# A change to a kernel

A Trainium2 kernel in raw Bass. Each change is traced through the code before it is run; then its result is given, and at the end why.

## The inputs

From the reference program:

~~~python
D_MODEL = 1024
BATCH = 1
SEQ = 512
DEPTH = 2
DEC_BATCH = 8
DEC_SEQ = 4
PAST_LEN = 256
PAGE_SIZE = 128
N_EVEN = (DEPTH + 1) // 2
N_ODD = DEPTH // 2
RET_HEADS = 4
RET_DK = 128
RET_DV = 128
RET_CHUNK = 128
RET_THETA = 10000.0
SG_GROUPS = 4
SG_CH = 128
SG_CHUNK = 128
RET_W = RET_HEADS * RET_DK
SG_W = SG_GROUPS * SG_CH
EVEN_IN = 4 * RET_W + 2 * SG_W
EVEN_OUT = RET_HEADS * RET_DV + SG_W
NSA_HEADS = 16
NSA_KV = 4
HEAD_DIM = D_MODEL // NSA_HEADS
NSA_REP = NSA_HEADS // NSA_KV
NSA_Q_W = NSA_HEADS * HEAD_DIM
NSA_KV_W = 6 * NSA_KV * HEAD_DIM
ODD_IN = NSA_Q_W + NSA_KV_W + 3 * NSA_HEADS
CMP_LEN = 32
CMP_STRIDE = 16
SEL_BLK = 64
SEL_TOPK = 16
SEL_QBLK = 64
WINDOW = 512
WIN_BLK = 128
ROPE_DIM = HEAD_DIM // 4
ROPE_THETA = 500000.0
ATTN_SCALE = HEAD_DIM ** -0.5
D_FF = ((8 * D_MODEL // 3 + 127) // 128) * 128
CONV_W = 3
EPS = 1e-6
NEG = -1e30
FORCE = 1e9
kernel_name = 'retnet_gmlp_nsa_convffn_hybrid_step'
~~~

The reference program's inputs, by name, type and shape:

~~~text
x_prompt: float32 [1, 512, 1024]
x_sample: float32 [8, 4, 1024]
state_ret: float32 [1, 8, 4, 128, 128]
cache_cmp: float32 [1, 20, 128, 2, 4, 64]
cache_sel: float32 [1, 20, 128, 2, 4, 64]
state_win: float32 [1, 8, 256, 2, 4, 64]
state_ffn: float32 [2, 8, 2, 5632]
page_table: int32 [8, 2]
norm_mix_pre: float32 [2, 1024]
norm_mix_post: float32 [2, 1024]
norm_ffn_pre: float32 [2, 1024]
norm_ffn_post: float32 [2, 1024]
e_w_in: float32 [1, 1024, 3072]
e_w_out: float32 [1, 1024, 1024]
e_sg_ln_g: float32 [1, 512]
e_sg_ln_b: float32 [1, 512]
e_sg_w: float32 [1, 4, 128, 128]
e_sg_b: float32 [1, 4, 128]
o_w_in: float32 [1, 1024, 2608]
o_w_out: float32 [1, 1024, 1024]
o_pe_k: float32 [1, 32, 64]
o_pe_v: float32 [1, 32, 64]
o_phi_k: float32 [1, 32, 64, 64]
o_phi_v: float32 [1, 32, 64, 64]
f_w_in: float32 [2, 1024, 5632]
f_conv_w: float32 [2, 3, 5632]
f_conv_b: float32 [2, 5632]
f_w_out: float32 [2, 2816, 1024]
~~~

## The kernel

This version passes the check below. Parts that the changes do not touch are left out, as marked.

~~~python
from contextlib import ExitStack
import numpy as np
import concourse.bass as bass
from concourse import mybir
F32 = mybir.dt.float32
F32R = mybir.dt.float32r
ALU = mybir.AluOpType
ACT = mybir.ActivationFunctionType
AX_X = mybir.AxisListType.X
P = 128
D = 1024
DC = D // P
SEQ, DB, DS = 512, 8, 4
NS = DB * DS
# ... lines 15 to 17 left out
NT = 1 + SEQ // P
RH, DK = 4, 128
FF = 2816
FH = FF // P // 2
G, R, HD = 4, 4, 64
# ... lines 23 to 34 left out
UNIT = 2048
# ... lines 36 to 111 left out
UNITS = unit_plan()
FIRST_CHUNK = [sum(u[3] for u in UNITS[:n]) for n in range(len(UNITS) + 1)]
E_IN, E_OUT, F0 = 0, 12, 16
FFN_UNITS = 2 * (FH + DC)
O_IN = F0 + FFN_UNITS
O_OUT = O_IN + 11
F1 = O_OUT + 4
class Order:
    def __init__(self, eng, chain):
        self.eng, self.chain, self.count, self.last = eng, chain, {}, None
    def __call__(self, ins, sem=None):
# ... lines 123 to 125 left out
        self.last = (sem, self.count[id(sem)])
    def wait(self):
        self.eng.wait_ge(*self.last)
def build_program(nc, a, o):
    with ExitStack() as ctx:
# ... lines 131 to 135 left out
        place = {"at": 16512}
        def sb(name, shape, dt=F32, at=None):
            size = int(np.prod(shape[1:])) * 4
            size = (size + 31) // 32 * 32
            off = place["at"] if at is None else at
            assert off + size <= nc.sbuf_usable_end, (name, off, size)
            t = nc.alloc_sbuf_tensor_at(name, shape, dt, offset=off)
            if at is None:
                place["at"] = off + size
            return t
# ... lines 146 to 149 left out
        raw = sb("raw", [P, 2, UNIT])
# ... lines 151 to 161 left out
        R0 = place["at"]
# ... lines 163 to 176 left out
        sqm_t = sb("sqm", [P, 2, T], at=R0 + DC * T * 4)
        sqm = [sqm_t[:, 0, :], sqm_t[:, 1, :]]
        place["at"] = R0
# ... lines 180 to 186 stand in the diff
        cosE = sb("cosE", [P, T])
        sin_at = place["at"]
        sinE, swp = sb("sinE", [P, T]), sb("swp", [P, T])
        qdec, qdecs = sb("qdec", [P, RH, P]), sb("qdecs", [P, RH, NS])
        kdec, batch_of = sb("kdec", [P, 8]), sb("batch_of_sb", [NS, DB])
        decs, same_s, row_of_s = sb("decs", [NS, RH, NS]), sb("same_sb", [NS, NS]), sb("row_sb", [4, NS])
        lnt_at = place["at"]
        lnt, lng, lnb = sb("lnt", [P, 512]), sb("lng", [P, 512]), sb("lnb", [P, 512])
        tril = sb("tril", [P, P])
        lns = sb("lns", [P, 4, NT * 4])
        vB = sb("vB", [NS, DB, P])
# ... lines 198 to 203 stand in the diff
        place["at"] = R0
        xin = sb("xin", [P, NT, D])
        gin = sb("gin", [8, D])
        sqx_t = sb("sqx", [P, 2, T])
        sqx = [sqx_t[:, 0, :], sqx_t[:, 1, :]]
        place["at"] = R0 + (DC + 2) * T * 4
# ... lines 210 to 214 left out
        assert place["at"] <= top - 2 * FH * P * 4 - DB * 2 * NCS * 4
        place["at"] = R0
        qN = sb("qN", [P, NT, D])
        KV_AT = place["at"]
        kvN, gN = sb("kvN", [P, NT, 3 * 512]), sb("gN", [P, NT, 48])
        cosO, sinO, rt = sb("cosO", [P, NT, 8]), sb("sinO", [P, NT, 8]), sb("rt", [P, 4, NT * 32])
        kcP, vcP, vcPt = sb("kcP", [P, 2, NCP]), sb("vcP", [NCP, 2, P]), sb("vcPt", [P, 2, NCP])
        O1 = place["at"]
# ... lines 223 to 225 left out
        place["at"] = O1
        qT1, ksT, kwT = sb("qT1", [P, R, SEQ]), sb("ksT", [P, 2, SEQ]), sb("kwT", [P, 2, SEQ])
        pr = sb("pr", [P, 4, 2, SEQ])
# ... lines 229 to 234 stand in the diff
        pT_rows = sb("pT_rows", [P, 2, 2, 3 * 512], at=KV_AT + 3 * 512 * 4)
        pT = pT_rows[:, :, :, 0:SEQ]
        qS = sb("qS", [P, DB, 2, 2, 32])
        gS, mask_new, pair_of = sb("gS", [P, DB, 3]), sb("mask_new_sb", [P, DB, NS]), sb("pair_of_sb", [P, 2, NCS])
        mask_s = sb("mask_s", [P, 2, KW])
        rows0 = sb("rows0", [P, 2, 2, NPG, 512], at=R0)
        rows1 = sb("rows1", [P, 2, 2, NPG, 512], at=R0 + (NT * D + 1536) * 4)
        row_slot = [rows0[:, 0], rows0[:, 1], rows1[:, 0], rows1[:, 1]]
        place["at"] = O1
# ... lines 244 to 249 left out
        yout = sb("yout", [P, NT, D], at=R0 + DC * T * 4 + 64)
        gemm = [ctx.enter_context(nc.psum_tensor(f"gemm{n}", [P, 2, 512], F32)) for n in range(2)]
        misc = ctx.enter_context(nc.psum_tensor("misc", [P, 4, 512], F32))
        b4, b5, b6, b7 = (misc[:, n, :] for n in range(4))
# ... lines 254 to 259 stand in the diff
            return ap.rearrange("p (a b) -> p a b", a=4)
        raw_ready = [sem("raw_ready0"), sem("raw_ready1")]
        hi_ready, lo_ready = sem("hi_ready"), sem("lo_ready")
        gemm_done = sem("gemm_done")
        evacuated = [sem("evacuated0"), sem("evacuated1")]
# ... lines 265 to 329 left out
        def heads_of(t, g):
            return qN[:, t, (g // 2) * 512:(g // 2) * 512 + 512].rearrange("p (r g d) -> p r g d", r=R, g=2)[:, :, g % 2, :]
        def sample_heads(z):
# ... lines 333 to 335 left out
            def dst(h):
# ... lines 337 to 351 left out
        def unit_source(u):
# ... lines 353 to 360 left out
            elif kind in ("even_in", "even_out"):
                w = {"even_in": a["e_w_in"], "even_out": a["e_w_out"]}[kind][0]
                yield raw[:, s, :].rearrange("p (k n) -> p k n", k=DC), w[:, 256 * n:256 * n + 256].rearrange("(k p) n -> p k n", p=P)
            elif kind == "odd_in":
                width = 48 if n == 10 else 256
                yield (raw[:, s, :].rearrange("p (k n) -> p k n", k=DC)[:, :, 0:width],
                       a["o_w_in"][0][:, 256 * n:256 * n + width].rearrange("(k p) n -> p k n", p=P))
        def unit_view(t, u):
            kind, _, n, _ = UNITS[u]
# ... lines 370 to 375 left out
        for u in range(len(UNITS)):
            total[u % 2] += 16 * {"ffn_in": 2, "odd_out": 4}.get(UNITS[u][0], 1)
# ... lines 378 to 384 left out
        def _(sp):
            sp.dma_start(ident[:, :], a["ident"]).then_inc(ident_in, 16)
            sp.dma_start(xin[0:NS, 0, :], a["x_sample"].rearrange("b s d -> (b s) d")).then_inc(x_in, 16)
            for n in range(2):
                sp.dma_start(xin[:, 1 + 2 * n:3 + 2 * n, :], a["x_prompt"][0][256 * n:256 * n + 256, :].rearrange("(t p) d -> p t d", p=P)).then_inc(x_in, 16)
# ... lines 390 to 395 stand in the diff
                for half in range(2):
                    u0 = (F0 if layer == 0 else F1) + half * (FH + DC)
                    w_in = a["f_w_in"][layer].rearrange("(k p) (c n) -> p k c n", p=P, n=P)
                    w_out = a["f_w_out"][layer][half * FH * P:(half + 1) * FH * P, :].rearrange("(k p) (m n) -> p k m n", p=P, n=P)
                    def load_in(slot, i):
                        for ab in range(2):
                            sp.dma_start(raw[:, slot, :].rearrange("p (k n) -> p k n", k=DC)[:, :, P * ab:P * ab + P],
                                         w_in[:, :, i + (ab * 2 * FH + half * FH), :]).then_inc(raw_ready[slot], 16)
                    with sp.Fori(0, FH // 2) as t:
                        for z in range(2):
                            sp.wait_ge(lo_ready, t * 2 + (u0 + z - 1))
                            load_in((u0 + z) % 2, t * 2 + z)
                    u1 = u0 + FH
                    sp.wait_ge(lo_ready, u1 - 2)
                    load_in((u1 - 1) % 2, FH - 1)
                    with sp.Fori(0, DC // 2) as t:
                        for z in range(2):
                            slot = (u1 + z) % 2
                            sp.wait_ge(lo_ready, t * 2 + (u1 + z - 1))
                            sp.dma_start(raw[:, slot, 0:FH * P].rearrange("p (k n) -> p k n", k=FH),
                                         w_out[:, :, t * 2 + z, :]).then_inc(raw_ready[slot], 16)
            for u in range(F0):
                if u == E_OUT + 3:
                    sp.wait_ge(phase, 2 * N_BAR)
                    for z, phi in enumerate((phiK, phiV)):
                        src = a[("o_phi_k", "o_phi_v")[z]][0].rearrange("(t l) d e -> l d t e", l=2)
                        for l in range(2):
                            sp.dma_start(phi[64 * l:64 * l + 64, :, :], src[l]).then_inc(phi_in, 16)
# ... lines 424 to 427 left out
            for sem_ in qk_ev:
                sp.wait_ge(sem_, 6)
# ... lines 430 to 434 left out
        def _(pe):
# ... lines 436 to 441 left out
            def take_slot(c):
                if c >= 2:
                    pe.wait_ge(evacuated[c % 2], c // 2)
            def feature_chunk(u, j, nk, xh, xl, fill=None, ks=None, m=P, act_from=None, part_of=(0, None)):
                c = FIRST_CHUNK[u] + j
                width = P if nk == FH else 256
                if part_of[0] == 0:
                    take_slot(c)
                for n_k, k in list(enumerate(ks or range(nk)))[part_of[0]:part_of[1]]:
# ... lines 451 to 456 left out
                    for part, (w, x) in enumerate(((wh, xh), (wh, xl), (wl, xh))):
                        for n in range(2):
                            ins = pe.matmul(gemm[c % 2][0:m, n, 0:TH], w, x[:, k, n * TH:(n + 1) * TH],
                                            start=(n_k == 0 and part == 0), stop=(n_k == nk - 1 and part == 2))
                if part_of[1] is None:
                    order(ins, gemm_done)
            def token_products(u, k, t, bank, width=256):
                ts = tile_start(t)
                wh, wl = wH[:, u % 2, k * 256:k * 256 + width], wL[:, u % 2, k * 256:k * 256 + width]
                xh, xl = hH[:, k, ts:ts + P], hL[:, k, ts:ts + P]
# ... lines 467 to 477 stand in the diff
                take_slot(c)
                take_slot(c + 1)
                for k in range(DC):
                    pe.wait_ge(h_ready, DC * fill + k + 1)
                    for t in range(NT):
                        ins = token_products(u, k, t, first_bank(c, t))
                        if k == DC - 1:
                            order(ins, gemm_done)
            def first_pair(u, fill):
                c = FIRST_CHUNK[u]
                take_slot(c)
                take_slot(c + 1)
                for k in range(DC):
                    pe.wait_ge(h_ready, DC * fill + k + 1)
                    for j in range(2):
                        at = k * 256 + j * P
                        wh, wl = wH[:, u % 2, at:at + P], wL[:, u % 2, at:at + P]
                        for part, (w, x) in enumerate(((wh, hH), (wh, hL), (wl, hH))):
                            for z in range(2):
                                ins = pe.matmul(gemm[(c + j) % 2][:, z, 0:TH], w, x[:, k, z * TH:(z + 1) * TH],
                                                start=(k == 0 and part == 0), stop=(k == DC - 1 and part == 2))
                        if k == DC - 1:
                            order(ins, gemm_done)
# ... lines 501 to 600 left out
            def mix_tokens():
                pe.wait_ge(svn_ready, 1)
                pe.wait_ge(gates_sev, 1)
                for c in range(NT):
                    if c >= 2:
                        pe.wait_ge(mix_ready, c - 1)
                    for g in range(4):
                        if c == 0:
                            ins = pe.matmul(misc[:, 0, g * NS:(g + 1) * NS], svn[0:NS, 0, g * P:(g + 1) * P], wmS[:, g, :], start=True, stop=True)
                        else:
                            ins = pe.matmul(misc[:, c % 2, g * P:(g + 1) * P], svn[:, c, g * P:(g + 1) * P], wmT[:, g, :], start=True, stop=True)
# ... lines 612 to 620 left out
                order(ins, gates_s)
            for n in range(12):
                u = E_IN + n
                unit(u)
# ... lines 625 to 632 stand in the diff
                        if n >= 8 and j == 0:
                            if n == 8:
                                pe.wait_ge(mix_ready, NT)
                                sample_scores()
                            retention_scores(n - 8)
                            sample_outputs(n - 8)
                        elif n >= 8:
                            retention_values(n - 8)
                            sample_states(n - 8)
                        elif n == 4 and j == 0:
# ... lines 643 to 645 left out
            last = FIRST_CHUNK[E_OUT] - 1
            pe.wait_ge(evacuated[last % 2], last // 2 + 1)
            for h in range(RH):
                pe.wait_ge(hsq, h + 1)
                for n in range(2):
                    ins = pe.matmul(gemm[last % 2][32 * h:32 * h + 32, n, 0:TH], mean_k[:, :], hsqs[h % 2][:, n * TH:(n + 1) * TH],
# ... lines 652 to 657 left out
            pe.wait_ge(s0_ready, RH)
            pe.wait_ge(hrec, 1)
            for h in range(RH):
# ... lines 661 to 677 left out
            def compress(z, l0, l1):
# ... lines 679 to 682 left out
                if z and l0 == 0:
                    last = FIRST_CHUNK[F0] - 1
                    pe.wait_ge(evacuated[1], last // 2 + 1)
# ... lines 686 to 725 left out
            def ffn_product(weight_slot, chunk, j, nk, xh, xl):
                width, (count, odd) = P if nk == FH else 256, chunk
                pe.wait_ge(evacuated[odd], count)
# ... lines 729 to 735 left out
                ins.then_inc(gemm_done, 1)
# ... lines 737 to 802 left out
            def turn_rows():
                pe.wait_ge(o_ropes, 1)
                last = FIRST_CHUNK[O_IN + 2] - 1
                for c in (last - 1, last):
                    pe.wait_ge(evacuated[c % 2], c // 2 + 1)
                for z in range(4):
                    for t in range(4):
                        turn(misc[:, z, t * P:(t + 1) * P], kvN[:, t + 1, z * P:(z + 1) * P], cp_turned if t == 3 else None)
# ... lines 811 to 818 left out
            for n in range(11):
                u = O_IN + n
                unit(u)
                if UNITS[u][2] == 10:
                    feature_chunk(u, 0, DC, hH, hL, m=48)
                    c = FIRST_CHUNK[u]
                    pe.wait_ge(evacuated[c % 2], c // 2 + 1)
                    for t in range(NT):
                        turn(b5[:, 48 * t:48 * t + 48], gT[:, tile_start(t):tile_start(t) + P], g_turned if t == NT - 1 else None, k=48)
# ... lines 828 to 835 stand in the diff
                    compress_prompt((n - 5) // 2)
                elif n == 8:
                    pe.wait_ge(cp_set, 2)
                    for j in range(2):
# ... lines 840 to 842 left out
            for z in range(8):
                turn(b4[:, z * NS:(z + 1) * NS], qN[0:NS, 0, z * P:(z + 1) * P], qs_turned if z == 7 else None, k=NS)
            meet(pe, order, 3)
            def scores(n):
                j, qt, w, r, br = attention_unit(n)
                slot = gemm[n % 2]
# ... lines 849 to 851 left out
                if w == 0:
                    for r in range(R):
# ... lines 854 to 1015 left out
        def _(act):
            order = Order(act, act_c)
            def activate(out, in_, func, sem_=None, **kw):
                order(act.activation(out, in_, func, **kw), sem_)
            def split_hi(u):
# ... lines 1021 to 1023 left out
                if u >= 2:
                    act.wait_ge(gemm_done, FIRST_CHUNK[u - 1])
# ... lines 1026 to 1035 left out
            def fill_hi(fill, k, src, first=0):
                if k == first and fill:
                    act.wait_ge(gemm_done, FIRST_CHUNK[FILL_AFTER[fill]])
# ... lines 1039 to 1043 left out
            def chunk_ready(c):
                act.wait_ge(gemm_done, c + 1)
                return gemm[c % 2]
# ... lines 1047 to 1058 left out
            for n in range(12):
                u = E_IN + n
                split_hi(u + 1)
                what = UNITS[u][2]
                for j in range(UNITS[u][3]):
                    c = FIRST_CHUNK[u] + j
                    if what < 4:
                        rc = 2 * what + j
                        ps = chunk_ready(c)
                        if rc:
                            act.wait_ge(roped, rc)
# ... lines 1070 to 1076 stand in the diff
                    elif what in (6, 7):
                        activate(halves(silu_g[:, 2 * (what - 6) + j, :]), chunk_ready(c)[:, :, 0:TH], ACT.Silu, evacuated[c % 2])
            load_root()
            act.wait_ge(o_ev, 4)
            act.wait_ge(so_ev, 4)
            for h in range(RH):
# ... lines 1083 to 1087 left out
            act.wait_ge(hsum, RH)
            activate(halves(kT[:, 0, :]), gemm[(FIRST_CHUNK[E_OUT] - 1) % 2][:, :, 0:TH], ACT.Sqrt, hroot, bias=eps[:, 0:1])
# ... lines 1090 to 1093 left out
            def take_pages(first):
                if first == DB * NPG - 2:
                    act.wait_ge(pe_clear, 2)
                    act.wait_ge(pe_turned, 2)
                    for g2 in range(2):
                        activate(cT[:, :, :, g2, 2 * DB, 0:2], b7[:, 0:32].rearrange("p (z h s) -> p z s h", z=2, h=2), ACT.Copy, pe_ev if g2 else None)
                for n in (first, first + 1):
                    b, z = n // 2, n % 2
                    act.wait_ge(page_turned, n + 1)
                    for g2 in range(2):
                        activate(cT[:, z, :, g2, 0:2 * DB, :].rearrange("p s (j b) u -> p j s b u", j=2)[:, :, :, b, :],
                                 misc[:, 1 + n % 2, :].rearrange("p (j g u s) -> p g j s u", j=2, g=2, s=8)[:, g2], ACT.Copy, page_ev if g2 else None)
            def take_blocks(z):
                ps = gemm[1][:, 0, :] if z else b7
# ... lines 1108 to 1118 left out
            def project_out(first, n):
                for i in range(4):
# ... lines 1121 to 1123 left out
                    for j in range(2):
# ... lines 1125 to 1129 left out
                        act.wait_ge(evacuated[c % 2], c // 2 + 1)
# ... lines 1131 to 1141 left out
            def ffn(layer, n):
# ... lines 1143 to 1146 left out
                for half in range(2):
                    for i in range(FH):
                        u, e = first + half * (FH + DC) + i, (2 * layer + half) * FH + i
                        U = up[e % 2]
                        for j in range(2):
                            c = FIRST_CHUNK[u] + j
                            ps = chunk_ready(c)
# ... lines 1154 to 1164 left out
                            act.wait_ge(evacuated[c % 2], c // 2 + 1)
# ... lines 1166 to 1177 left out
                        if i == 0:
                            act.wait_ge(gemm_done, FIRST_CHUNK[first + half * (FH + DC)])
                        activate(aH[:, i, :], gated[:, :], ACT.Copy, act_hi)
                    for m in range(DC):
# ... lines 1182 to 1186 left out
                        else:
                            act.wait_ge(evacuated[c % 2], c // 2 + 1)
# ... lines 1189 to 1194 left out
            def tail_out(e, i, half, layer):
# ... lines 1196 to 1198 left out
                activate(rows_out[:, i * P:(i + 1) * P], b7[0:64, 0:P], ACT.Copy, tail_ev)
# ... lines 1200 to 1207 left out
            for n in range(11):
                u = O_IN + n
                split_hi(u + 1)
                what = UNITS[u][2]
                if what == 10:
                    c = FIRST_CHUNK[u]
                    activate(halves(gT[:, :]), chunk_ready(c)[0:48, :, 0:TH], ACT.Sigmoid, evacuated[c % 2])
# ... lines 1215 to 1224 stand in the diff
                        activate(kvN[:, t, (what - 4) * 256:(what - 3) * 256], ps[:, 0:256], ACT.Copy, evacuated[c % 2])
                if n == 3:
                    for z in range(4):
                        act.wait_ge(cp_turned, z + 1)
                        for g2 in range(2):
                            tokens = misc[64 * g2:64 * g2 + 64, z, :].rearrange("p (u s l) -> p l s u", s=8, l=2)
                            for l in range(2):
                                activate(cPT[64 * l:64 * l + 64, z // 2, :, g2, z % 2, :], tokens[:, l, :, :], ACT.Copy, cp_ev if g2 and l else None)
                elif n in (5, 7):
# ... lines 1234 to 1237 left out
                elif n == 8:
                    act.wait_ge(vp_turned, 1)
                    activate(vcP[:, :, :], b4[0:NCP, 0:2 * P].rearrange("p (j e) -> p j e", j=2), ACT.Copy)
            meet(act, order, 3)
            def exps(n):
                _, qt, w, _, _ = attention_unit(n)
                if w == 0:
                    act.wait_ge(c_sub, n // 9 + 1)
                    part = pr[:, n % 4, :, 0:R * NCP]
# ... lines 1247 to 1270 left out
            act.wait_ge(gemm_done, FIRST_CHUNK[O_OUT])
# ... lines 1272 to 1318 left out
            for z in range(4):
                dst, src = sample_heads(z)
# ... lines 1321 to 1336 left out
        def _(dve):
            order = Order(dve, dve_c)
            def split_lo(u):
                if u >= LAST_UNIT:
                    return
                dve.wait_ge(hi_ready, u + 1)
                order(dve.tensor_tensor(unit_view(wL, u), unit_view(raw, u), unit_view(wH, u).bitcast(F32), ALU.subtract), lo_ready)
# ... lines 1344 to 1352 left out
            def norm_fill(n, fill):
                if n:
                    rec(n)
                else:
                    dve.wait_ge(root_ready, 1)
                    order(dve.reciprocal(rr[:, :], rq[:, :]), rec_ready)
                    split_lo(0)
# ... lines 1360 to 1366 left out
            def residual(n):
                rec(n)
                for k in range(DC + 1):
# ... lines 1370 to 1372 left out
                    if k:
                        dve.wait_ge(y_scaled, DC * (n // 2) + k)
                        order(dve.tensor_tensor(xT[:, k - 1, :], xT[:, k - 1, :], y[:, k - 1, :], ALU.add), x_ready)
                order.wait()
            dve.wait_ge(xt_turned, 1)
            order(dve.tensor_copy(xT[:, :, 0:NS], misc[:, 2, 0:DC * NS].rearrange("p (c t) -> p c t", c=DC)), gain_ready)
            for dc in range(DC):
                dve.wait_ge(xt_turned, dc + 2)
                order(dve.tensor_copy(xT[:, dc, NS:T], misc[:, 1 + 2 * (dc % 2), :]), xt_ready)
            dve.wait_ge(xt_turned, DC + 2)
# ... lines 1383 to 1388 stand in the diff
                order(dve.tensor_tensor(wmT[:, :, :], by4(b7), tril[:, :].unsqueeze(1).to_broadcast([P, 4, P]), ALU.mult), gate_ready)
                dve.wait_ge(gates_s, 1)
                order(dve.tensor_tensor(wmS[:, :, :], b5[0:NS, 0:4 * NS].rearrange("p (g i) -> p g i", g=4),
                                        same_s[:, :].unsqueeze(1).to_broadcast([NS, 4, NS]), ALU.mult), gates_sev)
            def layer_norm():
                dve.wait_ge(e_in, E_LOADS)
                allx = svn[:, :, :].rearrange("p t (g c) -> p (t g) c", g=4)
                def per_group(row):
                    return lns[:, row, :].unsqueeze(2).to_broadcast([P, 4 * NT, P])
                order.wait()
# ... lines 1399 to 1406 stand in the diff
                    order.wait()
                    order(dve.tensor_reduce(lns[:, 1, 4 * t:4 * t + 4], by4(lnt[:, :]), AX_X, ALU.add),
                          ln_var if t == NT - 1 else None)
            def layer_norm_scaled():
                allx = svn[:, :, :].rearrange("p t (g c) -> p (t g) c", g=4)
                def per_group(row):
                    return lns[:, row, :].unsqueeze(2).to_broadcast([P, 4 * NT, P])
                dve.wait_ge(ln_root, 1)
                order(dve.reciprocal(lns[:, 3, :], lns[:, 2, :]))
                order.wait()
                order(dve.tensor_tensor(allx, allx, per_group(3), ALU.mult))
                for op, vec in ((ALU.mult, lng), (ALU.add, lnb)):
                    order.wait()
                    order(dve.tensor_tensor(svn[:, :, :], svn[:, :, :], vec[:, :].unsqueeze(1).to_broadcast([P, NT, 512]), op),
                          svn_ready if vec is lnb else None)
            def rope(c, what, j):
                rc = 2 * what + j
                dst, h = (qT, rc) if what < 2 else (kT, rc - 4)
                scale = 1.0 if what < 2 else DK ** -0.5
                dve.wait_ge(swapped, rc + 1)
                order(dve.scalar_tensor_tensor(halves(dst[:, h, :]), gemm[c % 2][:, :, 0:TH], scale, halves(cosE[:, :]),
                                               ALU.mult, ALU.mult), evacuated[c % 2])
                order(dve.scalar_tensor_tensor(swp[:, :], swp[:, :], scale, sinE[:, :], ALU.mult, ALU.mult))
                order.wait()
                order(dve.tensor_tensor(dst[:, h, :], dst[:, h, :], swp[:, :], ALU.add), roped)
# ... lines 1432 to 1457 left out
            def sample_outputs(h):
# ... lines 1459 to 1462 left out
                order(dve.tensor_tensor(vB[:, :, :], vN[0:NS, 0, h * P:(h + 1) * P].unsqueeze(1).to_broadcast([NS, DB, P]),
                                        batch_of[:, :].unsqueeze(2).to_broadcast([NS, DB, P]), ALU.mult), vb_ready)
            def sample_states(h):
                dve.wait_ge(s0_done, h + 1)
                for bb, bank in enumerate((b4, b5)):
                    part = s0[:, 4 * bb:4 * bb + 4, h % 2, :]
                    order(dve.scalar_tensor_tensor(part, part, float(GAMMA[h] ** DS), by4(bank), ALU.mult, ALU.add),
                          s0_ready if bb else None)
            def mix_tokens():
                for c in range(NT):
                    dve.wait_ge(mixed, c + 1)
                    w = NS if c == 0 else P
                    ps = misc[:, c % 2, 0:4 * w].rearrange("p (g i) -> p g i", g=4)
                    if c:
                        order(dve.tensor_tensor(uT[:, :, tile_start(c):tile_start(c) + P], ps, sgb[:, :, :], ALU.add), mix_ready)
                    else:
# ... lines 1479 to 1496 stand in the diff
                        order(dve.tensor_tensor(halves(uT[:, m, :]), halves(uT[:, m, :]), gemm[c % 2][:, :, 0:TH], ALU.mult), evacuated[c % 2])
                    if n >= 8 and j == 0:
                        if n == 8:
# ... lines 1500 to 1502 left out
                    elif n >= 8:
                        retention_values(n - 8)
                        sample_states(n - 8)
# ... lines 1506 to 1511 stand in the diff
                    mix_tokens()
            last = FIRST_CHUNK[E_OUT] - 1
            dve.wait_ge(evacuated[last % 2], last // 2 + 1)
            for h in range(RH):
# ... lines 1516 to 1521 left out
            for h in range(RH + 1):
                if h < RH:
# ... lines 1524 to 1528 left out
            def project_out(first):
                for i in range(4):
                    split_lo(first + i + 1)
# ... lines 1532 to 1543 left out
            def ffn(layer):
                first = F0 if layer == 0 else F1
                for half in range(2):
                    for i in range(FH):
                        u, e = first + half * (FH + DC) + i, (2 * layer + half) * FH + i
                        U = up[e % 2]
                        for j in range(2):
                            w = rows_t[:, i, 32 * (2 * j + half):32 * (2 * j + half) + 32]
                            dve.wait_ge(tap0, 2 * e + j + 1)
                            order(dve.scalar_tensor_tensor(conv[:, j, :], U[:, j, 1:1 + CW], w[:, 17:18], conv[:, j, :], ALU.mult, ALU.add))
                            order.wait()
                            order(dve.scalar_tensor_tensor(conv[:, j, :], U[:, j, 2:2 + CW], w[:, 18:19], conv[:, j, :], ALU.mult, ALU.add), conv_done)
                            if j == 0 and u != F1:
                                split_lo(u + 1)
# ... lines 1558 to 1567 left out
                    for m in range(DC):
                        u = first + half * (FH + DC) + FH + m
                        split_lo(u + 1)
                        if half:
                            c = FIRST_CHUNK[u]
                            dve.wait_ge(gemm_done, c + 1)
                            order(dve.tensor_tensor(halves(y[:, m, :]), halves(y[:, m, :]), gemm[c % 2][:, :, 0:TH], ALU.add), evacuated[c % 2])
            project_out(E_OUT)
            residual(1)
            norm_fill(2, 2)
# ... lines 1578 to 1592 stand in the diff
                    else:
                        x = kvN[:, :, (what - 4) * 256:(what - 3) * 256].rearrange("p t (g d) -> p t g d", g=G)
                    x1, x2 = x[:, :, :, 0:8], x[:, :, :, 8:16]
                    ta, tb, tc, td = (rt[:, z, :].rearrange("p (t h d) -> p t h d", t=NT, h=4) for z in range(4))
                    cos = cosO[:, :, :].unsqueeze(2).to_broadcast([P, NT, 4, 8])
                    sin = sinO[:, :, :].unsqueeze(2).to_broadcast([P, NT, 4, 8])
                    for dst, p1, p2 in ((ta, x1, cos), (tb, x2, sin), (tc, x2, cos), (td, x1, sin)):
                        order(dve.tensor_tensor(dst, p1, p2, ALU.mult))
                    order.wait()
                    order(dve.tensor_tensor(x1, ta, tb, ALU.subtract))
                    order(dve.tensor_tensor(x2, tc, td, ALU.add), o_ropes)
                    order.wait()
# ... lines 1605 to 1607 left out
            order.wait()
            for j in range(2):
                for g2 in range(2):
                    half = slice(64 * g2, 64 * g2 + 64)
                    order(dve.tensor_copy(qS[half, :, j, g2, 0:16].rearrange("p b (r n) -> p r b n", r=R),
                                          b4[half, j * P:(j + 1) * P].rearrange("p (r b n) -> p r b n", r=R, b=DB)))
            meet(dve, order, 3)
            def mask(n):
# ... lines 1616 to 1619 left out
                if w == 0:
# ... lines 1621 to 1623 left out
                    order.wait()
                    order(dve.tensor_reduce(cmx[:, :, :], part, AX_X, ALU.max))
                    order.wait()
# ... lines 1627 to 1632 left out
            def normalise(n):
# ... lines 1634 to 1641 left out
                order.wait()
                order(dve.reciprocal(crs[:, 1, :, :], crs[:, 0, :, :]))
                order.wait()
# ... lines 1645 to 1667 left out
            dve.wait_ge(gemm_done, FIRST_CHUNK[O_OUT])
# ... lines 1669 to 1687 left out
            order.wait()
# ... lines 1689 to 1691 left out
            order.wait()
            order(dve.reciprocal(rsc[:, :, 2], rss[:, :, 2]))
            order.wait()
            dve.wait_ge(gs_in, GS_LOADS)
            order(dve.tensor_tensor(rsc[:, :, 2], rsc[:, :, 2], gS[:, :, 0], ALU.mult))
            order.wait()
            order(dve.tensor_tensor(css[:, :, :], css[:, :, :], rsc[:, :, 2].unsqueeze(2).to_broadcast([P, DB, NCS]), ALU.mult))
            order.wait()
# ... lines 1700 to 1705 left out
            for b in range(DB):
# ... lines 1707 to 1716 left out
                for br in range(2):
# ... lines 1718 to 1720 left out
                    order.wait()
                    order(dve.tensor_scalar(prs[:, b % 2, br, :], prs[:, b % 2, br, :], rsc[:, b, br:br + 1], gS[:, b, br + 1:br + 2], ALU.mult, ALU.mult), s_scaled)
            take_outputs(DB - 1)
            for z in range(4):
                dve.wait_ge(o_hi, 8 + 4)
                dst, src = sample_heads(z)
# ... lines 1727 to 1735 left out
        def _(pool):
# ... lines 1737 to 1740 left out
            for dst, src in ((spread[:, :, :], a["spread"].rearrange("p (q m) -> p q m", q=4)),
                             (gin[0:2, :], a["norm_mix_pre"]), (gin[2:4, :], a["norm_mix_post"]),
                             (gin[4:6, :], a["norm_ffn_pre"]), (gin[6:8, :], a["norm_ffn_post"])):
                pool.dma_start(dst, src).then_inc(loads, 16)
            order(pool.memset(pool_mark[:, :], 0.0), phase)
            pool.wait_ge(raw_ready[0], landed[0])
            for dst, src in ((decay[:, :, :], by4(a["decay"])), (decs[:, :, :], by4(a["decay_s"])),
# ... lines 1748 to 1753 left out
                pool.dma_start(dst, src).then_inc(e_in, 16)
# ... lines 1755 to 1759 left out
            pool.dma_start(o["sg_v_sample"][0].rearrange("b s w -> (b s) w"), svn[0:NS, 0, :]).then_inc(e_out, 16)
            for h in range(RH):
                pool.wait_ge(s0_ready, h + 1)
                pool.dma_start(o["ret_state_sample"][0, :, h].rearrange("b d v -> d b v"), s0[:, :, h % 2, :]).then_inc(s0_out, 16)
                if h == RH - 1:
                    pool.wait_ge(st_ready, 4)
                    pool.dma_start(o["ret_state_prompt"][0, 0].rearrange("h d v -> d h v"), st[:, :, :]).then_inc(e_out, 16)
# ... lines 1767 to 1790 left out
            def ffn(layer):
                order(pool.memset(rows_in[:, :], 0.0))
                if layer == 0:
                    order.wait()
# ... lines 1795 to 1799 left out
                order.wait()
# ... lines 1801 to 1804 left out
                for half in range(2):
                    for i in range(FH):
# ... lines 1807 to 1816 left out
                        for j in range(2):
                            c = FIRST_CHUNK[first + half * (FH + DC) + i] + j
                            pool.wait_ge(evacuated[c % 2], c // 2 + 1)
# ... lines 1820 to 1830 left out
            for dst, src in ((cosO[:, :, :], a["cos_odd"].rearrange("p (t d) -> p t d", t=NT)),
                             (sinO[:, :, :], a["sin_odd"].rearrange("p (t d) -> p t d", t=NT))):
                pool.dma_start(dst, src).then_inc(trig_in, 16)
# ... lines 1834 to 1838 left out
            def store_rows(br, sem_):
                name = ("cmp_rows", "sel_rows", "win")[br]
                last = FIRST_CHUNK[O_IN + 2 * br + 2] - 1
                pool.wait_ge(o_ropes, br + 1)
                for c in (last - 1, last):
                    pool.wait_ge(evacuated[c % 2], c // 2 + 1)
                dst = o[f"{name}_prompt"][0, 0].rearrange("(t p) z g d -> p t (z g d)", p=P)
                pool.dma_start(dst, kvN[:, 1:NT, 512 * br:512 * br + 512]).then_inc(sem_, 16)
                if br < 2:
                    dst = o[f"{name}_sample"][0].rearrange("b s z g d -> (b s) (z g d)")
                    pool.dma_start(dst, kvN[0:NS, 0, 512 * br:512 * br + 512]).then_inc(rows_out_done, 16)
                else:
                    for b in range(DB):
                        pool.dma_start(win_out[b, PAST:KS, :], kvN[DS * b:DS * (b + 1), 0, 512 * br:512 * br + 512]).then_inc(rows_out_done, 16)
# ... lines 1853 to 1856 left out
            for dst, src in ((causal[:, :], a["causal"]), (cmask[:, :, :], by4(a["cmp_mask"])), (cvalid[:, :, :], by4(a["cmp_valid"]))):
                pool.dma_start(dst, src).then_inc(b_in, 16)
# ... lines 1859 to 1863 left out
            order.wait()
            pool.wait_ge(gates_out, 48)
            for g in range(G):
                for r in range(R):
                    at = 32 * g + DS * r
                    pool.dma_start(gS[at:at + DS, :, :], scratch.rearrange("(b n) h e -> n h b e", b=DB)[:, g * R + r, :, :]).then_inc(gs_in, 16)
            for dst, src in ((mask_new[:, :, :], a["mask_new"].rearrange("p (b m) -> p b m", b=DB)),
                             (pair_of[:, :, :], a["pair_of"].rearrange("p (j m) -> p j m", j=2))):
                pool.dma_start(dst, src).then_inc(gs_in, 16)
# ... lines 1873 to 1901 left out
            for m0, m1 in ((0, 4), (4, 7), (7, 8)):
                pool.wait_ge(out_ev, 2 * m1)
                cols = slice(m0 * P, m1 * P)
                pool.dma_start(o["y_prompt"][0].rearrange("(t p) d -> p t d", p=P)[:, :, cols], yout[:, 1:NT, cols]).then_inc(out_stored, 16)
# ... lines 1906 to 1943 left out
~~~

## The check

Each version is built for the chip and then run in the instruction-level simulator with its race detector on. The run must end, and the outputs must be finite and agree with the reference within bounds. A version can fail by a data race, a semaphore race, a deadlock, NaN or inf, wrong values, a read of memory that it has not written, or a refusal by the build. The simulator fills memory that was never written with NaN and refuses most reads of bytes that still belong to an earlier tile.

## Change 1, to the kernel above

~~~diff
--- before.py
+++ after.py
@@ -180,7 +180,9 @@
         qT, kT = sb("qT", [P, RH, T]), sb("kT", [P, RH, T])
         vN, svn = sb("vN", [P, NT, 512]), sb("svn", [P, NT, 512])
         silu_g, uT = sb("silu_g", [P, RH, T]), sb("uT", [P, RH, T])
-        kN, qd, st = sb("kN", [P, RH, P]), sb("qd", [P, RH, P]), sb("st", [P, RH, P])
+        kN, qd = sb("kN", [P, RH, P]), sb("qd", [P, RH, P])
+        st_at = place["at"]
+        st = sb("st", [P, RH, P])
         decay, inner = sb("decay_sb", [P, RH, P]), sb("inner", [P, RH, P])
         sgb, wmT, sgw = sb("sgb", [P, 4, P]), sb("wmT", [P, 4, P]), sb("sgw", [P, 4, P])
         wmS = sb("wmS", [NS, 4, NS])
@@ -198,6 +200,7 @@
         s0 = sb("s0", [P, DB, 2, P])
         place["at"] = lnt_at
         kNs = sb("kNs", [NS, RH, P])
+        xsE = sb("xsE", [P, DC, NS], at=st_at)
         place["at"] = sin_at
         qds, inner_s = sb("qds", [P, RH, NS]), sb("inner_s", [NS, RH, NS])
         hsqs = [swp, cosE]
@@ -229,6 +232,7 @@
         causal = sb("causal_sb", [P, SEQ])
         cmask, cvalid = sb("cmask", [P, 4, NCP]), sb("cvalid", [P, 4, NCP])
         cmx, crs = sb("cmx", [P, 2, R]), sb("crs", [P, 3, 2, R])
+        xsO = sb("xsO", [P, DC, NS], at=R0 + 87808)
         negmax, rsum, rscale = sb("negmax", [P, 4, 2]), sb("rsum", [P, 4, 2]), sb("rscale", [P, 4, 2])
         qT0 = sb("qT0", [P, R, SEQ], at=HL_AT + 4 * T * 4)
         qTs = [qT0, qT1]
@@ -254,6 +258,10 @@
         scratch = nc.dram_tensor("gate_scratch", (NS, 16, 3), F32).ap()
         def first_bank(c, t):
             return b7 if t == NT - 1 else gemm[(c + t) % 2][:, t // 2, :]
+        def tile_of(u, j):
+            if u in (E_IN, O_IN):
+                return j
+            return (1, 0, 2, 3, 4)[j]
         def halves(ap):
             return ap.rearrange("p (a b) -> p a b", a=2)
         def by4(ap):
@@ -390,6 +398,8 @@
             def load_unit(u):
                 if u >= 2:
                     sp.wait_ge(lo_ready, u - 1)
+                    if UNITS[u - 2][3] == NT and u - 2 not in (E_IN, O_IN):
+                        sp.wait_ge(gemm_done, FIRST_CHUNK[u - 2] + 2)
                 for dst, src in unit_source(u):
                     sp.dma_start(dst, src).then_inc(raw_ready[u % 2], 16)
             def load_ffn(layer):
@@ -467,11 +477,20 @@
                 for part, (x, w) in enumerate(((xh, wh), (xh, wl), (xl, wh))):
                     ins = pe.matmul(bank[:, 0:width], x, w, start=(k == 0 and part == 0), stop=(k == DC - 1 and part == 2))
                 return ins
-            def token_chunk(u, t):
-                c = FIRST_CHUNK[u] + t
+            def token_chunk(u, j):
+                c = FIRST_CHUNK[u] + j
                 take_slot(c)
                 for k in range(DC):
-                    ins = token_products(u, k, t, first_bank(c, 0))
+                    ins = token_products(u, k, tile_of(u, j), first_bank(c, 0))
+                order(ins, gemm_done)
+            def sample_chunk(u, j, xs):
+                c = FIRST_CHUNK[u] + j
+                take_slot(c)
+                for k0 in range(0, DC, 4):
+                    for q in range(4):
+                        k = k0 + q
+                        ins = pe.matmul(gemm[c % 2][32 * q:32 * q + 32, 0, 0:256], xs[:, k, :], raw[:, u % 2, k * 256:(k + 1) * 256],
+                                        start=(k0 == 0), stop=(k0 == 4))
                 order(ins, gemm_done)
             def first_tiles(u, fill):
                 c = FIRST_CHUNK[u]
@@ -625,8 +644,11 @@
                 if n == 0:
                     first_tiles(u, 0)
                 elif UNITS[u][3] == 5:
-                    for t in range(NT):
-                        token_chunk(u, t)
+                    for j in range(NT):
+                        if tile_of(u, j):
+                            token_chunk(u, j)
+                        else:
+                            sample_chunk(u, j, xsE)
                 else:
                     for j in range(2):
                         feature_chunk(u, j, DC, hH, hL)
@@ -828,8 +850,11 @@
                 elif n == 0:
                     first_tiles(u, 3)
                 else:
-                    for t in range(NT):
-                        token_chunk(u, t)
+                    for j in range(NT):
+                        if tile_of(u, j):
+                            token_chunk(u, j)
+                        else:
+                            sample_chunk(u, j, xsO)
                 if n == 3:
                     turn_rows()
                 elif n in (5, 7):
@@ -1070,7 +1095,9 @@
                         activate(halves(swp[0:64, :]), ps[64:128, :, 0:TH], ACT.Copy)
                         activate(halves(swp[64:128, :]), ps[0:64, :, 0:TH], ACT.Copy, swapped)
                     elif what < 6:
-                        activate(vN[:, j, 256 * (what % 2):256 * (what % 2) + 256], chunk_ready(c)[:, 0, 0:256], ACT.Copy, evacuated[c % 2])
+                        if tile_of(u, j) == 0:
+                            continue
+                        activate(vN[:, tile_of(u, j), 256 * (what % 2):256 * (what % 2) + 256], chunk_ready(c)[:, 0, 0:256], ACT.Copy, evacuated[c % 2])
                         if n == 3 and j == 1:
                             act.wait_ge(ln_var, 1)
                             activate(lns[:, 2, :], lns[:, 1, :], ACT.Sqrt, ln_root, bias=eps[:, 0:1], scale=1.0 / P)
@@ -1215,10 +1242,13 @@
                     act.wait_ge(g_turned, 1)
                     activate(gN[:, :, :], b5[:, 0:48 * NT].rearrange("p (t e) -> p t e", t=NT), ACT.Copy, g_ready)
                     continue
-                for t in range(NT):
-                    c = FIRST_CHUNK[u] + t
+                for j in range(NT):
+                    t = tile_of(u, j)
+                    if n and t == 0:
+                        continue
+                    c = FIRST_CHUNK[u] + j
                     chunk_ready(c)
-                    ps = first_bank(FIRST_CHUNK[u], t) if n == 0 else gemm[c % 2][:, 0, :]
+                    ps = first_bank(FIRST_CHUNK[u], j) if n == 0 else gemm[c % 2][:, 0, :]
                     if what < 4:
                         activate(heads_of(t, what), ps[:, 0:256].rearrange("p (r d) -> p r d", r=R), ACT.Copy, evacuated[c % 2])
                     elif what < 10:
@@ -1383,6 +1413,7 @@
             order(dve.tensor_copy(gains[:, :, :], gemm[1][:, 0, 0:DC * 8].rearrange("p (c t) -> p c t", c=DC)), gain_ready)
             order.wait()
             norm_fill(0, 0)
+            order(dve.tensor_copy(xsE[:, :, :], y[:, :, 0:NS]))
             meet(dve, order, 0)
             def gate_weights():
                 dve.wait_ge(gate_turned, 1)
@@ -1399,8 +1430,10 @@
                 order(dve.tensor_reduce(lns[:, 3, :], allx, AX_X, ALU.add))
                 order.wait()
                 order(dve.tensor_scalar(lns[:, 0, :], lns[:, 3, :], -1.0 / P, None, ALU.mult))
+                sample_rows(E_IN + 2, vN[0:NS, 0, 0:256])
                 order.wait()
                 order(dve.tensor_tensor(allx, allx, per_group(0), ALU.add))
+                split_lo(E_IN + 3)
                 for t in range(NT):
                     order.wait()
                     order(dve.tensor_tensor(lnt[:, :], svn[:, t, :], svn[:, t, :], ALU.mult))
@@ -1479,18 +1512,31 @@
                         for g in range(4):
                             order(dve.tensor_tensor(uT[:, g, 0:NS].rearrange("p (b i) -> p b i", b=DB), ps[:, g, :].rearrange("p (b i) -> p b i", b=DB),
                                                     sgb[:, g, 0:DS].unsqueeze(1).to_broadcast([P, DB, DS]), ALU.add), mix_ready if g == 3 else None)
+            def sample_rows(u, dst, view=lambda ps: ps):
+                c = FIRST_CHUNK[u] + 1
+                ps = [view(gemm[c % 2][32 * q:32 * q + 32, 0, 0:256]) for q in range(4)]
+                dve.wait_ge(gemm_done, c + 1)
+                order(dve.tensor_copy(dst, ps[0]))
+                for q in range(1, 4):
+                    order.wait()
+                    order(dve.tensor_tensor(dst, dst, ps[q], ALU.add), evacuated[c % 2] if q == 3 else None)
             for n in range(12):
                 u = E_IN + n
-                split_lo(u + 1)
+                if n != 2:
+                    split_lo(u + 1)
                 what = UNITS[u][2]
                 for j in range(UNITS[u][3]):
                     c = FIRST_CHUNK[u] + j
                     if what < 4:
                         rope(c, what, j)
+                    elif what >= 10 and tile_of(u, j) == 0 and n:
+                        order(dve.memset(svn[:, 0, 256 * (what % 2):256 * (what % 2) + 256], 0.0))
+                        order.wait()
+                        sample_rows(u, svn[0:NS, 0, 256 * (what % 2):256 * (what % 2) + 256])
                     elif what >= 10:
                         dve.wait_ge(gemm_done, c + 1)
                         ps = first_bank(FIRST_CHUNK[u], j) if n == 0 else gemm[c % 2][:, 0, :]
-                        order(dve.tensor_copy(svn[:, j, 256 * (what % 2):256 * (what % 2) + 256], ps[:, 0:256]), evacuated[c % 2])
+                        order(dve.tensor_copy(svn[:, tile_of(u, j), 256 * (what % 2):256 * (what % 2) + 256], ps[:, 0:256]), evacuated[c % 2])
                     elif what in (8, 9):
                         m = 2 * (what - 8) + j
                         dve.wait_ge(gemm_done, c + 1)
@@ -1506,6 +1552,7 @@
                 if n == 1:
                     layer_norm()
                 elif n == 3:
+                    sample_rows(u, vN[0:NS, 0, 256:512])
                     layer_norm_scaled()
                     gate_weights()
                 elif n == 4:
@@ -1578,15 +1625,27 @@
             ffn(0)
             residual(3)
             norm_fill(4, 3)
+            order(dve.tensor_copy(xsO[:, :, :], y[:, :, 0:NS]))
             order.wait()
             meet(dve, order, 2)
             for n in range(11):
                 u = O_IN + n
                 split_lo(u + 1)
+                if n == 0:
+                    order(dve.memset(kvN[:, 0, 256:3 * 512], 0.0))
+                elif n == 1:
+                    order(dve.memset(qN[:, 0, :], 0.0))
+                    order.wait()
                 what = UNITS[u][2]
+                if n and what < 4:
+                    sample_rows(u, heads_of(0, what)[0:NS], lambda ps: ps.rearrange("p (r d) -> p r d", r=R))
+                elif n and what < 10:
+                    sample_rows(u, kvN[0:NS, 0, (what - 4) * 256:(what - 3) * 256])
                 if what in (4, 6, 8, 0, 1, 2, 3):
-                    last = FIRST_CHUNK[u + 1] - 1
-                    dve.wait_ge(evacuated[last % 2], last // 2 + 1)
+                    if n:
+                        order.wait()
+                    for last in (FIRST_CHUNK[u + 1] - 2, FIRST_CHUNK[u + 1] - 1):
+                        dve.wait_ge(evacuated[last % 2], last // 2 + 1)
                     dve.wait_ge(trig_in, 32)
                     if what < 4:
                         x = qN[:, :, (what // 2) * 512:(what // 2) * 512 + 512].rearrange("p t (r g d) -> p t r g d", r=R, g=2)[:, :, :, what % 2, :]
~~~

### Trace

1. Hunks in diff order.
 - `st_at` is recorded before `st`. `xsE` [P,8,32] (1024 bytes) is laid over `st`, and `xsO` is placed at R0+87808.
 - `tile_of(u, j)` is the identity for E_IN and O_IN, otherwise (1,0,2,3,4).
 - SP `load_unit` gains a wait on `gemm_done` before it refills `raw`.
 - PE `token_chunk` takes j, and the new `sample_chunk` writes gemm[c%2][32q:32q+32, 0, 0:256] from `xs` and `raw`.
 - The PE loops for E and O choose between the two.
 - ACT skips tile 0 with `continue` in the vN branch and in the O branch.
 - DVE copies y into xsE and xsO. `sample_rows` sums four quadrants and increments `evacuated`. It is called in layer_norm, at n == 3, in the svn branch and in the O loop. split_lo(E_IN+3) moves into layer_norm, and memsets of kvN, qN and svn are added.
 - The DVE O loop now waits on the last two chunks.

2. Unit order. layer_norm runs after n=1, so n=0 and 1 are the svn units (what 10 and 11). `sample_rows(E_IN + 2, vN[0:NS, 0, 0:256])` makes n=2 what 4, and `sample_rows(u, vN[0:NS, 0, 256:512])` makes n=3 what 5. With five chunks each, FIRST_CHUNK is 0, 5, 10, 15, 20 for n=0..4. Sample chunks are 6, 11 and 16.

3. Is xsE placed on live bytes? From R0: qT and kT take 17408, vN and svn 20480, silu_g and uT 17408, kN and qd 4096. st_at is therefore R0+59392. xin, gin and sqx end at R0+28928, below it. xsE ends at R0+60416, inside st, and decay starts at R0+61440. PE last reads xsE in chunk 16, while retention work starts at n=8. The early users of st lie in left-out lines, but nothing printed touches it sooner. No clash is seen.

4. Does the copy into xsE read finished y? The rest of norm_fill is left out, so its waits cannot be quoted. The copy precedes meet(dve, order, 0), and PE first reads xsE in chunk 6. No fault is shown in the printed lines.

5. Is `sample_chunk` legal? The stationary operand is fp32 [128,32], the moving operand fp32 [128,256], and the output 32 partitions at 0/32/64/96 in one bank. The Trainium skill's PSUM page says start clears bits per bank × quadrant. The four groups, each with k0=0 then k0=4, are in different quadrants, so none clears another's bits. The q=3 matmul of k0=4 carries gemm_done, and matmuls complete in program order per the TensorE page. DVE reads one PSUM and one SBUF tensor at a time, which is legal.

6. Can SP overwrite raw under `sample_chunk`? load_unit(3) waits lo_ready 2, and because UNITS[1][3] is 5 it waits gemm_done ≥ 5+2 = 7, so chunks 5 and 6 are complete. load_unit(4) waits ≥ 12, which covers chunk 11. load_unit(5) waits ≥ 17, which covers chunk 16. Unit 0 has no raw reader on PE. This closes.

7. n=1 on DVE. j=0 copies tile 1 from chunk 5. j=1 memsets svn[:,0,256:512], then order.wait(), then sample_rows waits gemm_done ≥ 7, adds q=1..3 with a wait before each, and increments evacuated[0] at q=3. Chunk 8 then gets its slot at evacuated[0] ≥ 4 (chunks 0, 2, 4, 6). Correct.

8. n=2. After n=1, layer_norm calls sample_rows for chunk 11 before split_lo(3). PE needs unit 2's halves (split_lo(2) was issued at n=1) and evacuated[1] ≥ 5, met by chunks 1, 3, 5, 7 and 9. Chunk 11 completes, gemm_done reaches 12, and DVE increments evacuated[1] to 6. The next order.wait() waits on that semaphore with DVE's own count. All six increments are DVE's, so if lines 123 to 125 count own increments, 6 is exact. split_lo(3) needs hi_ready 4. ACT's split_hi(3) needs gemm_done ≥ 10, which holds. No cycle here, and the layer_norm loop reaches `ln_var` at t=4.

9. n=3 on ACT, with what=5 and u=E_IN+3. At j=0 tile_of gives 1: vN[:,1,256:512] is copied from chunk 15, and `if n == 3 and j == 1` is false. At j=1 tile_of(u, 1) gives 0, so `if tile_of(u, j) == 0: continue` fires. What else stood behind that point? The same branch body, one indentation level, holds `if n == 3 and j == 1: act.wait_ge(ln_var, 1)` and `activate(lns[:, 2, :], lns[:, 1, :], ACT.Sqrt, ln_root, ...)`. The continue jumps over it. At j=2, 3 and 4 the test j == 1 is false. The Sqrt is never emitted on any trip, and ln_root gets no increment from it.

10. Who waits for ln_root? DVE at n=3 runs split_lo(4), then sample_rows for chunk 16 (gemm_done ≥ 17), increments evacuated[0], and enters layer_norm_scaled, whose first instruction is `dve.wait_ge(ln_root, 1)`. No other printed line increments ln_root. DVE stops there for good. ACT goes on to n=4: rc=0 is moved and `swapped` rises, then rc=1 waits for chunk 21 and, after it, for `roped` 1, which only DVE's rope raises. PE cannot get past `svn_ready` in mix_tokens. SP waits lo_ready. Every engine is stuck.

11. Remaining places. In the O loop, sample_rows ends on evacuated, and a following `order.wait()` uses DVE's own count of a semaphore that ACT also raises. If the left-out lines of Order count only own increments, that wait passes too early and the rope could race with the addition. This lies far behind n=3 of the even layer. The overlap of xsO at R0+87808 also concerns a later phase.

12. Weighing. Up to chunk 16 the accesses close where printed. The skipped Sqrt is certain on every schedule and comes before the odd-layer doubt. The forecast is a deadlock with DVE on `ln_root` ≥ 1.

Verdict before the run: it deadlocks (chance of passing: 3 in 100).

### Result

The version deadlocked.

~~~text
DeadlockException: Deadlock detected!
simulate(): machine quiescent with 52 timeline(s) still parked — deadlock:
  core 0 I-11938: parked on SemWait { wait: SyncWait { sync_type: semaphore, id: 151, ant_name: Some("ln_root"), wait_mode: sem_ge_imm, wait_value: Some(1), wait_reg: None }, receive_overhead_ns: 7 }
  core 0 I-1311: parked on SemWait { wait: SyncWait { sync_type: semaphore, id: 147, ant_name: Some("gate_ready"), wait_mode: sem_ge_imm, wait_value: Some(1), wait_reg: None }, receive_overhead_ns: 29 }
[cut]
~~~

## Trying a fix

Steps 9 and 10 found it: the message's ln_root ≥ 1 is DVE's wait in layer_norm_scaled; gate_ready ≥ 1 follows, since gate_weights comes afterwards. The rest is cut. The Sqrt can be emitted before the tile-0 continue; the odd-layer continue skips only copies.

~~~diff
--- before.py
+++ after.py
@@ -1096,10 +1096,10 @@
                         activate(halves(swp[64:128, :]), ps[0:64, :, 0:TH], ACT.Copy, swapped)
                     elif what < 6:
+                        if n == 3 and j == 1:
+                            act.wait_ge(ln_var, 1)
+                            activate(lns[:, 2, :], lns[:, 1, :], ACT.Sqrt, ln_root, bias=eps[:, 0:1], scale=1.0 / P)
                         if tile_of(u, j) == 0:
                             continue
                         activate(vN[:, tile_of(u, j), 256 * (what % 2):256 * (what % 2) + 256], chunk_ready(c)[:, 0, 0:256], ACT.Copy, evacuated[c % 2])
-                        if n == 3 and j == 1:
-                            act.wait_ge(ln_var, 1)
-                            activate(lns[:, 2, :], lns[:, 1, :], ACT.Sqrt, ln_root, bias=eps[:, 0:1], scale=1.0 / P)
                     elif what in (6, 7):
                         activate(halves(silu_g[:, 2 * (what - 6) + j, :]), chunk_ready(c)[:, :, 0:TH], ACT.Silu, evacuated[c % 2])
~~~

ACT now reaches the Sqrt once, after chunk 15. DVE raises ln_var after chunk 11 and split_lo(E_IN + 3), whose split_hi ACT issued at n == 2, so no cycle forms. In the odd layer the order.wait() after sample_rows may be early, but the two evacuated waits also cover the sample chunk. The placement of xsO among left-out tensors, and other left-out readers, remain the main risk. Chance of passing: 77 in 100.

The patched version passed the check.

The run confirms that emitting the Sqrt once, on the j = 1 trip, ends the deadlock, and the check finds no second fault behind it; the patched version was not run on a chip. The patch cures the fault: it only moves the statement ahead of the `continue`, adds no wait and gives up no part of the change. Placing it after the copy of tile 2, on the j = 2 trip, would also do.

## Why change 1 failed

The deciding rule comes from the code: a wait for 1 on a semaphore with no emitted increment cannot be met. Before the change the branch had no `continue`, so its j = 1 trip reached the Sqrt. A chip would hang too (not run): the Trainium skill's page on debugging hangs lists unsatisfiable semaphore waits as a cause.

The trace in hindsight. The forecast of a deadlock was right, and steps 9 and 10 decided it by the true cause. Step 11 is false in "the rope could race with the addition". In each odd-layer unit with both a sample chunk and a rope, that chunk is j = 1, and the change adds a wait for j = 3 to the old one for j = 4. The j = 3 chunk has the sample's parity, and its threshold `last // 2 + 1` counts every chunk of that parity, the sample included, so the last addition is ordered before the rope. The patched version keeps those waits and passes. Step 10's list of other parked engines leans partly on left-out lines, as do steps 4 and 8, and it leaves out the wait for `gate_ready` that the message shows.

To carry over. When a change adds a `continue` to a loop or remaps its index, check every one-off statement later in that body, above all one that raises a semaphore, and confirm that its trip still reaches it.
